# A change to a kernel

A Trainium2 kernel in raw Bass. Each change is traced through the code before it is run; then its result is given, and at the end why.

## The inputs

From the reference program:

~~~python
D_MODEL = 1024
BATCH = 1
SEQ = 256
DEPTH = 2
CHUNK = 64
N_MIXERS = 2
N_HEADS = 16
HEAD_DIM = D_MODEL // N_HEADS
IDX_HEADS = 8
IDX_DIM = 64
TOPK_MAX = 256
Q_BLOCK = 128
ATTN_SPLITS = (D_MODEL, 2 * D_MODEL, 3 * D_MODEL,
               3 * D_MODEL + IDX_HEADS * IDX_DIM,
               3 * D_MODEL + IDX_HEADS * IDX_DIM + IDX_DIM)
ATTN_PROJ = 3 * D_MODEL + IDX_HEADS * IDX_DIM + IDX_DIM + IDX_HEADS
SSM_WIDTH = D_MODEL
SSM_GROUP = 16
SSM_GROUPS = SSM_WIDTH // SSM_GROUP
SSM_STATE = 64
SSM_GROUP_BLOCK = 16
D_FF = 2816
CONV_WIDTH = 3
EPS = 1e-6
kernel_name = 'hybrid_dsa_s5_convffn_adaln'
_drawn_inputs = setup_inputs
def setup_inputs(seed: int = 0) -> dict:
    key = jax.random.key(seed)
    ks = jax.random.split(key, 24)
    f32 = jnp.float32
    n_attn = (DEPTH + 1) // 2
    n_ssm = DEPTH // 2
    G, P, GS = SSM_GROUPS, SSM_STATE, SSM_GROUP
    def nrm(k, shape, std):
        return std * jax.random.normal(k, shape, f32)
    lam_im_base = math.pi * jnp.arange(P, dtype=f32)
    return {
        'x': nrm(ks[0], (BATCH, SEQ, D_MODEL), 1.0),
        'c': nrm(ks[1], (BATCH, D_MODEL), 1.0),
        'mod_w': nrm(ks[2], (DEPTH, D_MODEL, 6 * D_MODEL), 0.5 * D_MODEL ** -0.5),
        'mod_b': nrm(ks[3], (DEPTH, 6 * D_MODEL), 0.02),
        'norm_mix_g': 1.0 + nrm(ks[4], (DEPTH, D_MODEL), 0.02),
        'norm_ffn_g': 1.0 + nrm(ks[5], (DEPTH, D_MODEL), 0.02),
        'attn_w_in': nrm(ks[6], (n_attn, D_MODEL, ATTN_PROJ), D_MODEL ** -0.5),
        'attn_w_out': nrm(ks[7], (n_attn, D_MODEL, D_MODEL), D_MODEL ** -0.5),
        'ssm_w_in': nrm(ks[8], (n_ssm, D_MODEL, SSM_WIDTH), D_MODEL ** -0.5),
        'ssm_lam_re': -0.5 + nrm(ks[9], (n_ssm, G, P), 0.01),
        'ssm_lam_im': lam_im_base + nrm(ks[10], (n_ssm, G, P), 0.01),
        'ssm_log_dt': jax.random.uniform(ks[11], (n_ssm, G), f32,
                                         minval=math.log(1e-3), maxval=math.log(1e-1)),
        'ssm_b_re': nrm(ks[12], (n_ssm, G, P, GS), (2.0 * GS) ** -0.5),
        'ssm_b_im': nrm(ks[13], (n_ssm, G, P, GS), (2.0 * GS) ** -0.5),
        'ssm_c_re': nrm(ks[14], (n_ssm, G, GS, P), 0.5),
        'ssm_c_im': nrm(ks[15], (n_ssm, G, GS, P), 0.5),
        'ssm_d': nrm(ks[16], (n_ssm, G, GS), 1.0),
        'ssm_w_glu': nrm(ks[17], (n_ssm, SSM_WIDTH, 2 * D_MODEL), SSM_WIDTH ** -0.5),
        'ffn_w_up': nrm(ks[18], (DEPTH, D_MODEL, 2 * D_FF), D_MODEL ** -0.5),
        'ffn_conv_w': nrm(ks[19], (DEPTH, CONV_WIDTH, 2 * D_FF), CONV_WIDTH ** -0.5),
        'ffn_conv_b': nrm(ks[20], (DEPTH, 2 * D_FF), 0.02),
        'ffn_w_down': nrm(ks[21], (DEPTH, D_FF, D_MODEL), D_FF ** -0.5),
        'final_g': 1.0 + nrm(ks[22], (D_MODEL,), 0.02),
    }
def setup_inputs(seed=0):
    import zlib
    import numpy as np
    out = dict(_drawn_inputs(seed))
    spreads = {}
    factors = {'norm_mix_g': 2.717,
     'norm_ffn_g': 6.643,
     'ssm_lam_re': 200.0,
     'ffn_conv_b': 7.192,
     'final_g': 24.568,
     'ssm_lam_im': 64.0,
     'ssm_log_dt': 64.0,
     'ssm_b_re': 64.0,
     'ssm_b_im': 64.0,
     'ssm_c_re': 64.0,
     'ssm_c_im': 64.0}
    for name, (base, spread) in spreads.items():
        noise = np.random.default_rng([zlib.crc32(name.encode()), seed]).standard_normal(out[name].shape)
        drawn = base * np.exp(spread * noise) if base else spread * noise
        out[name] = __import__('jax').numpy.asarray(drawn.astype(out[name].dtype))
    for name, factor in factors.items():
        out[name] = (out[name] * factor).astype(out[name].dtype)
    return out
~~~

## The kernel

This version passes the check below. Parts that the changes do not touch are left out, as marked.

~~~python
from contextlib import ExitStack
import numpy as np
import concourse.bass as bass
from concourse import mybir
from concourse.bass import ds
F32 = mybir.dt.float32
F32R = mybir.dt.float32r
ALU = mybir.AluOpType
ACT = mybir.ActivationFunctionType
AX = mybir.AxisListType
P = 128
D = 1024
KT = D // P
T = 256
HEADS, HD = 16, 64
PAIRS = HEADS // 2
IH = 8
KEEP = T // 4
FF = 2816
FT = FF // P
EPS = 1e-6
RAW, SPL = 6, 3
N_IN = 30
N_OUT = KT
N_FFN = 3 * FT
N_SIN = KT
N_GLU = 2 * KT
W_IN = 0
W_OUT = W_IN + N_IN
W_FFN0 = W_OUT + N_OUT
W_SIN = W_FFN0 + N_FFN
W_GLU = W_SIN + N_SIN
W_FFN1 = W_GLU + N_GLU
N_SLOTS = W_FFN1 + N_FFN
S_KI, S_WI, S_QI, S_Q, S_K, S_V = 0, 1, 2, 6, 14, 22
CH = 6 * D // 512
MS = 4
LCH = 4
NJ = T // LCH
PR = 32
TWO_PI = 6.283185307179586
ROUND = 12582912.0
C1, C2 = 6.28125, 0.0019350051879882812
C3 = TWO_PI - C1 - C2
NEG = -3.0e38
TAKEN = -3.3e38
MASKED = -1.0e30
PRM = ["lr", "li", "ldt", "dt", "th", "mag", "sin", "cos", "are", "aim", "cre", "cim", "rho", "frac",
       "t0", "t1", "t2", "t3"]
PRM_IN = 3
def build(nc, t):
    with ExitStack() as ctx:
        def sb(name, shape, dt=F32):
            return ctx.enter_context(nc.sbuf_tensor(name, shape, dt))
        def sem(name):
            return ctx.enter_context(nc.semaphore(name))
        x = sb("x", [P, KT, T])
        hh = sb("hh", [P, KT, T], F32R)
        hl = sb("hl", [P, KT, T], F32R)
# ... lines 60 to 69 left out
        ident = sb("ident", [P, P])
        ones = sb("ones", [P, P])
# ... lines 72 to 74 left out
        conv = sb("conv", [P, 2, 4, 2 * FT])
        modc = sb("modc", [P, 2 * 48])
        modb = sb("modb", [P, 2 * 48])
        gains = sb("gains", [P, 5, KT])
        amul = sb("amul", [P, 4, KT])
        dcol = sb("dcol", [P, KT])
        rstd = sb("rstd", [P, T])
        jrow = sb("jrow", [P, NJ])
        slope = sb("slope", [P, HEADS])
        epsc = sb("epsc", [P, 1])
        zrow = sb("zrow", [1, 512], mybir.dt.bfloat16)
        tmp = tmp8[:].rearrange("p (k t) -> p k t", k=KT)
        def carve(cursor, n):
            a = arena[:, cursor[0]:cursor[0] + n]
            cursor[0] += n
            return a
# ... lines 91 to 133 left out
        def pr(name):
            return prm[:, PRM.index(name), :]
        acc = ctx.enter_context(nc.psum_tensor("acc", [P, 4, 512], F32))
        up = ctx.enter_context(nc.psum_tensor("up", [P, 2, 512], F32))
        gv = ctx.enter_context(nc.psum_tensor("gv", [P, 512], F32))
        misc = ctx.enter_context(nc.psum_tensor("misc", [P, 512], F32))
        cond_in = sem("cond_in")
        small_in = sem("small_in")
        x_in = sem("x_in")
        w_loaded = [sem(f"w_loaded{j}") for j in range(RAW)]
        m_loaded = [sem(f"m_loaded{j}") for j in range(MS)]
        hi_ready, lo_ready, slot_used = sem("hi_ready"), sem("lo_ready"), sem("slot_used")
        mod_used = sem("mod_used")
        gm_ready = sem("gm_ready")
        cols_done = sem("cols_done")
        mod_col = sem("mod_col")
        amul_ready = sem("amul_ready")
        set_up = sem("set_up")
        cond_ready = sem("cond_ready")
        prm_v, prm_a = sem("prm_v"), sem("prm_a")
        x_upd = sem("x_upd")
        sq_ready, ssum, rt_ready, rstd_ready, hp_ready = (
            sem("sq_ready"), sem("ssum"), sem("rt_ready"), sem("rstd_ready"), sem("hp_ready"))
        act_hi, act_lo = sem("act_hi"), sem("act_lo")
        qkv_ready = sem("qkv_ready")
        idx_done, idx_relu, idx_acc = sem("idx_done"), sem("idx_relu"), sem("idx_acc")
        wit_ready = sem("wit_ready")
        sel = sem("sel")
        stage_ready, s_done, v_ready, bias_ready, sp_ready, mx_ready = (
# ... lines 163 to 180 left out
        N_SMALL = 11
        N_SSM = 4
        block = ctx.enter_context(nc.Block())
        @block.sync
        def _(sp_):
            def load_w(n, i=0, free=True):
                if free:
                    sp_.wait_ge(lo_ready, n + RAW * i - RAW + 1)
                sp_.dma_start(raw[:, n % RAW, :], t["w"][n + RAW * i, :, :]).then_inc(w_loaded[n % RAW], 16)
            def load_m(c, i=0):
                for s in range(MS):
                    if not (isinstance(c, int) and isinstance(i, int) and c + i == 0):
                        sp_.wait_ge(mod_used, (c + i - 1) * MS + s + 1)
                    sp_.dma_start(mraw[:, s, :], t["mw"][(c + i) * MS + s, :, :]).then_inc(m_loaded[s], 16)
            sp_.dma_start(craw[:], t["cond"]).then_inc(cond_in, 16)
            sp_.dma_start(modb[:], t["modb"]).then_inc(small_in, 16)
            load_m(0)
            for k in range(0, KT, 2):
                sp_.dma_start(x[:, k:k + 2, :], t["x"][:, k:k + 2, :]).then_inc(x_in, 16)
            load_m(1)
            for dst, name in ((ident[:], "ident"), (ones[:], "ones"), (prm[:, 0:PRM_IN, :], "prm"),
                              (conv[:], "conv"), (gains[:], "gains"), (dcol[:], "dcol"), (jrow[:], "jrow"),
                              (slope[:], "slope"), (epsc[:], "epsc"), (ndist, "ndist")):
                sp_.dma_start(dst, t[name]).then_inc(small_in, 16)
            load_m(2)
            load_m(3)
            for n in range(RAW):
                load_w(n, free=False)
            load_m(4)
            with sp_.Fori(0, 4) as i:
                for n in range(RAW, 2 * RAW):
                    load_w(n, i)
            for n in range(W_OUT, W_OUT + RAW):
                load_w(n)
            with sp_.Fori(0, 7) as i:
                load_m(5, i)
            load_w(W_OUT + 6)
            load_w(W_OUT + 7)
            for n in range(W_FFN0, W_FFN0 + RAW):
                load_w(n)
            load_m(CH)
            with sp_.Fori(0, 9) as i:
                for n in range(W_FFN0 + RAW, W_FFN0 + 2 * RAW):
                    load_w(n, i)
                load_m(CH + 1, i)
            for n in range(W_FFN0 + 10 * RAW, W_FFN0 + 11 * RAW):
                load_w(n)
            load_m(2 * CH - 2)
            for n in range(W_SIN, W_SIN + 3):
                load_w(n)
            load_m(2 * CH - 1)
            first = W_SIN + 3
            loops = (N_SLOTS - first) // RAW
            with sp_.Fori(0, loops) as i:
                for n in range(first, first + RAW):
                    load_w(n, i)
            for n in range(first + RAW * loops, N_SLOTS):
                load_w(n)
            for m in range(KT):
                sp_.wait_ge(fin_ready, m + 1)
                sp_.dma_start(t["out"][:, m, :], tmp[:, m, :]).then_inc(out_done, 16)
            sp_.wait_ge(out_done, 16 * KT)
        @block.tensor
        def _(pe):
            def three(out, n, cols, xh, xl, first, last, skip=False):
                w_h, w_l = whi[:, n % SPL, cols:cols + P], wlo[:, n % SPL, cols:cols + P]
                pe.matmul(out, w_h, xh, start=first, stop=False, skip_group_check=skip)
                pe.matmul(out, w_h, xl, start=False, stop=False, skip_group_check=skip)
                return pe.matmul(out, w_l, xh, start=False, stop=last, skip_group_check=skip)
            def project(out, n, i=0, phase=None):
                pe.wait_ge(lo_ready, n + RAW * i + 1)
                for k in range(KT):
                    if phase is not None:
                        pe.wait_ge(act_lo, KT * phase + k + 1)
                    mm = three(out, n, k * P, hh[:, k, :], hl[:, k, :], k == 0, k == KT - 1)
                mm.then_inc(slot_used, 1)
            def gemv(c, i=0):
                if not (isinstance(i, int) and c + i == 0):
                    pe.wait_ge(gm_ready, c + i)
                for s in range(MS):
                    pe.wait_ge(m_loaded[s], 16 * (c + i + 1))
                    for kk in range(2):
                        k = 2 * s + kk
                        j = k % 4
                        mm = pe.matmul(gv[32 * j:32 * j + 1, :], cond[:, k:k + 1], mraw[:, s, kk * 512:kk * 512 + 512],
                                       start=(k < 4), stop=(k >= 4))
                    mm.then_inc(mod_used, 1)
            def columns(c, i=0):
                pe.wait_ge(gm_ready, c + i + 1)
                if not (isinstance(i, int) and c + i == 0):
                    pe.wait_ge(mod_col, c + i)
                for q in range(4):
                    mm = pe.matmul(misc[:, q:q + 1], gm[:, q * P:(q + 1) * P], ones[:, 0:1], start=True, stop=True)
                mm.then_inc(cols_done, 1)
            def sum_squares(norm, chunks):
                if chunks:
                    pe.wait_ge(mod_col, chunks)
                for k in range(KT):
                    pe.wait_ge(sq_ready, KT * norm + k + 1)
                    mm = pe.matmul(misc[:, 256:512], ones[:], tmp[:, k, :], start=(k == 0), stop=(k == KT - 1))
                mm.then_inc(ssum, 1)
            pe.wait_ge(set_up, 2)
            pe.wait_ge(cond_ready, 1)
            gemv(0)
            pe.wait_ge(small_in, 16 * N_SMALL)
            for c in range(1, 4):
                gemv(c)
                columns(c - 1)
            columns(3)
            sum_squares(0, 4)
            for n in range(RAW):
                if n >= 2:
                    pe.wait_ge(qkv_ready, n - 1)
                project(up[:, n % 2, 0:T], n, phase=0 if n == 0 else None)
            pe.wait_ge(qkv_ready, RAW)
            pe.wait_ge(rt_ready, 1)
            for qt in range(2):
                mm = pe.transpose(misc[:, qt * P:(qt + 1) * P], qkv[:, S_WI, qt * P:(qt + 1) * P], ident[:])
            mm.then_inc(idx_done, 1)
            for step, (qt, keys) in enumerate(((1, T), (0, P))):
                if step:
                    pe.wait_ge(idx_relu, 1)
                for h in range(IH):
                    r = HD * (h % 2)
                    mm = pe.matmul(acc[:, h % 4, (h // 4) * T:(h // 4) * T + keys],
                                   qkv[r:r + HD, S_QI + h // 2, qt * P:(qt + 1) * P], qkv[r:r + HD, S_KI, 0:keys],
                                   start=True, stop=True)
                mm.then_inc(idx_done, 1)
            with pe.Fori(1, N_IN // RAW) as i:
                for n in range(RAW):
# ... lines 311 to 316 left out
                def scores(a):
                    pe.wait_ge(stage_ready, 3 * (2 * i + a + 1))
                    pe.wait_ge(act_lo, KT + 2 * i + a - 1)
                    for e in range(2):
                        r = HD * e
                        pe.matmul(acc[:, 2 * a + e, 0:T], stage[r:r + HD, a, 0, P:T], stage[r:r + HD, a, 1, :],
                                  start=True, stop=True)
                        pe.matmul(acc[:, 2 * a + e, T:T + P], stage[r:r + HD, a, 0, 0:P], stage[r:r + HD, a, 1, 0:P],
                                  start=True, stop=True)
                    for kt in range(2):
                        mm = pe.transpose(acc[:, 2 * a + kt, 384:512], stage[:, a, 2, kt * P:(kt + 1) * P], ident[:])
                    mm.then_inc(s_done, 1)
                def turn(a):
                    pe.wait_ge(p_ready, 4 * (2 * i + a + 1))
                    if a:
                        pe.wait_ge(tr_out, 2 * i + 1)
                    for e in range(2):
                        for b, src in ((0, T), (1, 0), (2, P)):
                            mm = pe.transpose(up[:, e, b * P:(b + 1) * P], sp[:, a, e, src:src + P], ident[:])
                    mm.then_inc(tr_done, 1)
                def values(a):
                    pe.wait_ge(tr_out, 2 * i + a + 1)
                    for e in range(2):
                        o = acc[HD * e:HD * e + HD, 2 * a, :]
                        pe.matmul(o[:, 0:T], vsb[:, a, 0, HD * e:HD * e + HD], pt[:, a, e, 0:T], start=True, stop=False)
                        mm = pe.matmul(o[:, P:T], vsb[:, a, 1, HD * e:HD * e + HD], pt[:, a, e, T:T + P],
                                       start=False, stop=True)
                    mm.then_inc(pv_done, 1)
# ... lines 345 to 352 left out
                columns(5, 2 * i)
                values(1)
            for m in range(KT):
                if m >= 4:
                    pe.wait_ge(x_upd, m - 3)
                project(acc[:, (m + 1) % 4, 0:T], W_OUT + m, phase=1 if m == 0 else None)
            sum_squares(1, CH)
            def ffn_phase(layer, base, phase):
                def up_step(par, n_v, i=0, phase=None):
                    project(up[:, par, 0:T], n_v, i, phase)
                    project(up[:, par, T:2 * T], n_v + 1, i)
                def down_step(par, n, i, s, last=False):
                    pe.wait_ge(lo_ready, n + RAW * i + 1)
                    pe.wait_ge(a_lo, FT * layer + s + 1)
                    for m in range(KT):
                        mm = three(acc[:, m // 2, (m % 2) * T:(m % 2 + 1) * T], n, m * P, ah[:, par, :], al[:, par, :],
                                   False, last, skip=True)
                    mm.then_inc(slot_used, 1)
                up_step(0, base, phase=phase)
                up_step(1, base + 2)
                for b in range(4):
                    pe.matmul(acc[:, b, :], zrow[:, 0:P], zrow[:], start=True, stop=True, skip_group_check=True)
                with pe.Fori(0, 10) as i:
                    if layer == 0:
                        gemv(CH, i)
                    for h in range(2):
                        n = base + 4 + 3 * h
                        down_step(h, n, i, 2 * i + h)
                        pe.wait_ge(conv_s, 4 * (FT * layer + 2 * i + h + 1))
                        up_step(h, n + 1, i)
                        if layer == 0 and h == 0:
                            columns(CH, i)
                if layer == 0:
                    gemv(2 * CH - 2)
                down_step(0, base + 64, 0, 20)
                if layer == 0:
                    columns(2 * CH - 2)
                down_step(1, base + 65, 0, 21, last=True)
                if layer == 0:
                    gemv(2 * CH - 1)
                    columns(2 * CH - 1)
            ffn_phase(0, W_FFN0, 2)
            sum_squares(2, 2 * CH)
            pe.wait_ge(pw, PW_TAB)
            for mt in range(KT):
                for q in range(4):
                    pair = mt * 4 + q
                    for r in range(2):
                        mm = pe.matmul(up[32 * q:32 * q + 32, mt // 4, (mt % 4) * P:(mt % 4 + 1) * P],
                                       bpow[:, r, pair, LCH - 1, :], cpow[:, :, r, pair * 32:pair * 32 + 32],
                                       start=(r == 0), stop=(r == 1))
            mm.then_inc(k_done, 1)
            pe.wait_ge(mod_col, 2 * CH)
            pe.wait_ge(rt_ready, 3)
            def transpose_b(mt):
                if mt:
                    pe.wait_ge(bt_act, mt)
                    pe.wait_ge(bt_dve, mt)
                for r, bank in ((0, gv), (1, misc)):
                    for q in range(4):
                        mm = pe.transpose(bank[:, q * P:(q + 1) * P], bpow_r[:, r, (4 * mt + q) * P:(4 * mt + q + 1) * P],
                                          ident[:])
                mm.then_inc(bt_done, 1)
            def stack_u(mt):
                pe.wait_ge(u_ready, mt + 1)
                for q in range(4):
                    for l in range(LCH):
                        mm = pe.matmul(acc[32 * l:32 * l + 32, mt % 2, T + q * NJ:T + (q + 1) * NJ],
                                       ident[:, 32 * q:32 * q + 32], u[:, mt, :, l], start=True, stop=True)
                mm.then_inc(st_done, 1)
            def inject(mt):
                pe.wait_ge(bt_act, mt + 1)
                pe.wait_ge(bt_dve, mt + 1)
                pe.wait_ge(st_ready, mt + 1)
                if mt >= 2:
                    pe.wait_ge(v_read, 2 * mt - 2)
                for r in range(2):
                    for q in range(4):
                        c = (4 * mt + q) * P
                        mm = pe.matmul(acc[:, 2 + mt % 2, (2 * q + r) * NJ:(2 * q + r + 1) * NJ],
                                       bpow_r[:, r, c:c + P], ust[:, mt % 2, q, :], start=True, stop=True)
                mm.then_inc(v_done, 1)
            def lags(mt):
                if mt == 0:
                    pe.wait_ge(k_out, 4)
                if mt >= 2:
                    pe.wait_ge(yv_ready, mt - 1)
                y = up[:, mt % 2, 0:T].rearrange("p (j l) -> p j l", l=LCH)
                for lag in range(LCH):
                    pe.matmul(y[:, :, lag:LCH], kbd[:, mt, lag, :], u[:, mt, :, 0:LCH - lag],
                              start=(lag == 0), stop=False, skip_group_check=True)
            def emit(mt):
# ... lines 445 to 448 left out
                for l in range(LCH):
                    for r in range(2):
                        for q in range(4):
                            pair = mt * 4 + q
                            mm = pe.matmul(y[32 * q:32 * q + 32, :, l], cpow[:, (l + 1) % 4, r, pair * 32:pair * 32 + 32],
                                           hst[:, r, q, :], start=False, stop=(l == LCH - 1 and r == 1),
                                           skip_group_check=True)
                mm.then_inc(y_done, 1)
            for m in range(KT + 2):
                if m < KT:
                    if m >= 2:
                        pe.wait_ge(st_ready, m - 1)
                    project(acc[:, m % 2, 0:T], W_SIN + m, phase=3 if m == 0 else None)
                    transpose_b(m)
                if 1 <= m <= KT:
                    inject(m - 1)
                    lags(m - 1)
                if m >= 2:
                    emit(m - 2)
                if m < KT:
                    stack_u(m)
            for m in range(KT):
                for g in range(2):
                    if m >= 2:
                        pe.wait_ge(glu_s, m - 1)
                    project(acc[:, 2 * (m % 2) + g, 0:T], W_GLU + 2 * m + g, phase=4 if m == 0 and g == 0 else None)
            sum_squares(3, 2 * CH)
            ffn_phase(1, W_FFN1, 5)
            sum_squares(4, 2 * CH)
        @block.scalar
        def _(act):
            def split_hi(n, i=0, ring=True):
                act.wait_ge(w_loaded[n % RAW], 16 * (n // RAW + 1 + i))
                if ring:
                    act.wait_ge(slot_used, n + RAW * i - SPL + 1)
                act.activation(whi[:, n % SPL, :], raw[:, n % RAW, :], ACT.Copy).then_inc(hi_ready, 1)
            def row_out(c, i=0):
                act.wait_ge(mod_used, MS * (c + i + 1))
                if not (isinstance(i, int) and c + i == 0):
                    act.wait_ge(cols_done, c + i)
                act.activation(gm[:], gv[:], ACT.Copy).then_inc(gm_ready, 1)
            def square(norm, k):
                if norm == 0:
                    if k % 2 == 0:
                        act.wait_ge(x_in, 64)
                else:
                    act.wait_ge(x_upd, KT * (norm - 1) + k + 1)
                act.activation(tmp[:, k, :], x[:, k, :], ACT.Square).then_inc(sq_ready, 1)
            def root(norm):
                act.wait_ge(ssum, norm + 1)
                act.activation(rstd[:], misc[:, 256:512], ACT.Sqrt, scale=1.0 / D, bias=epsc[:, 0:1]).then_inc(rt_ready, 1)
            def norm_hi(norm, phase, sh):
                for k in range(KT):
                    act.wait_ge(hp_ready, KT * norm + k + 1)
                    act.activation(hh[:, k, :], tmp[:, k, :], ACT.Identity, bias=modc[:, sh + k:sh + k + 1]).then_inc(act_hi, 1)
            act.wait_ge(cond_in, 16)
            act.activation(cond[:], craw[:], ACT.Silu).then_inc(cond_ready, 1)
# ... lines 506 to 537 left out
            with act.Fori(0, PAIRS // 2) as i:
# ... lines 539 to 545 left out
                def turned(a):
                    act.wait_ge(tr_done, 2 * i + a + 1)
                    act.activation(pt[:, a, :, :], up[:, :, 0:384], ACT.Copy).then_inc(tr_out, 1)
                def out_hi(a):
                    act.wait_ge(pv_done, 2 * i + a + 1)
                    act.activation(hh_f[:, ds((2 * i + a) * T, T)], acc[:, 2 * a, 0:T], ACT.Copy).then_inc(act_hi, 1)
                row_out(4, 2 * i)
                turned(0)
                row_out(5, 2 * i)
                turned(1)
                out_hi(0)
                out_hi(1)
            for m in range(KT):
                split_hi(W_OUT + m + SPL)
                square(1, m)
            root(1)
            norm_hi(1, 2, 24)
            def ffn_phase(layer, base):
                def chain_a(par, s, need):
                    act.wait_ge(slot_used, need)
                    for e in range(2):
                        act.activation(cb[:, par, e, :], up[:, par, e * T:(e + 1) * T], ACT.Identity,
                                       scale=conv[:, layer, 2, ds(s + e * FT, 1)],
                                       bias=conv[:, layer, 3, ds(s + e * FT, 1)]).then_inc(tap, 1)
                def chain_b(par, s, cnt, down_used=None):
                    act.wait_ge(conv_s, 4 * (cnt + 1))
                    act.activation(sg[:, par, :], cb[:, par, 1, :], ACT.Silu).then_inc(sg_ready, 1)
                    act.wait_ge(am, cnt + 1)
                    if down_used is not None:
                        act.wait_ge(slot_used, down_used)
                    act.activation(ah[:, par, :], ab[:, par, :], ACT.Copy).then_inc(a_hi, 1)
                off = FT * layer
                chain_a(0, 0, base + 2)
                split_hi(base + 3)
                chain_b(0, 0, off)
                split_hi(base + 4)
                split_hi(base + 5)
                with act.Fori(0, 10) as i:
                    for h in range(2):
                        par = 1 - h
                        chain_a(par, 2 * i + 1 + h, base + 4 + 3 * h + RAW * i)
                        if layer == 0 and h == 0:
                            row_out(CH, i)
                        split_hi(base + 6 + 3 * h, i)
                        chain_b(par, 2 * i + 1 + h, off + 2 * i + 1 + h, base + 2 + 3 * h + RAW * i)
                        split_hi(base + 7 + 3 * h, i)
                        split_hi(base + 8 + 3 * h, i)
                chain_a(1, FT - 1, base + 64)
                if layer == 0:
                    row_out(2 * CH - 2)
                chain_b(1, FT - 1, off + FT - 1, base + 62)
                if layer == 0:
                    act.wait_ge(pw, PW_TAB)
                    act.activation(tab, tab, ACT.Sin, scale=TWO_PI * (1 - 2 ** -23)).then_inc(tab_ready, 1)
                    row_out(2 * CH - 1)
            ffn_phase(0, W_FFN0)
            for n in range(SPL):
                split_hi(W_SIN + n)
            for k in range(KT):
                square(2, k)
            root(2)
            norm_hi(2, 3, 48)
            act.wait_ge(k_done, 1)
            act.wait_ge(kz, 1)
            for q in (1, 3):
                rows = slice(32 * q, 32 * q + 32)
                act.activation(kbd[rows, :, :, 32 * q:32 * q + 32],
                               up[rows, :, :].rearrange("p b (m l n) -> p (b m) l n", m=4, l=LCH),
                               ACT.Copy).then_inc(k_out, 1)
            def gelu(mt):
                act.wait_ge(yv_ready, mt + 1)
                act.activation(yg[:, mt, :], yv[:, mt % 2, :], ACT.Gelu_apprx_tanh).then_inc(yg_ready, 1)
            def hi(mt):
                act.wait_ge(yg_ready, mt + 1)
                act.activation(hh[:, mt, :], yg[:, mt, :], ACT.Copy).then_inc(act_hi, 1)
            for m in range(KT + 2):
                if m < KT:
# ... lines 623 to 656 left out
        def _(dve):
            def split_lo(n, i=0):
                dve.wait_ge(hi_ready, n + RAW * i + 1)
                dve.tensor_tensor(wlo[:, n % SPL, :], raw[:, n % RAW, :], whi[:, n % SPL, :].bitcast(F32),
                                  ALU.subtract).then_inc(lo_ready, 1)
            def col_out(c, i=0):
                dve.wait_ge(cols_done, c + i + 1)
                dve.tensor_tensor(modc[:, ds(4 * (c + i), 4)], misc[:, 0:4], modb[:, ds(4 * (c + i), 4)],
                                  ALU.add).then_inc(mod_col, 1)
            def scale_columns(norm, sc):
                dve.wait_ge(mod_col, (sc + 8) // 4)
                dve.scalar_tensor_tensor(amul[:, norm, :], modc[:, sc:sc + KT], 1.0, gains[:, norm, :],
                                         ALU.add, ALU.mult).then_inc(amul_ready, 1)
            def normalise(norm):
                dve.wait_ge(rt_ready, norm + 1)
                dve.reciprocal(rstd[:], rstd[:]).then_inc(rstd_ready, 1)
                dve.wait_ge(rstd_ready, norm + 1)
            def norm_out(norm, phase, sh):
                normalise(norm)
                dve.wait_ge(amul_ready, norm + 1)
                def scaled(k):
                    dve.scalar_tensor_tensor(tmp[:, k, :], x[:, k, :], amul[:, norm, k:k + 1], rstd[:],
                                             ALU.mult, ALU.mult).then_inc(hp_ready, 1)
                def low(k):
                    dve.wait_ge(act_hi, KT * phase + k + 1)
                    dve.scalar_tensor_tensor(hl[:, k, :], tmp[:, k, :], modc[:, sh + k:sh + k + 1],
                                             hh[:, k, :].bitcast(F32), ALU.add, ALU.subtract).then_inc(act_lo, 1)
                scaled(0)
                scaled(1)
                for k in range(KT):
                    low(k)
                    if k + 2 < KT:
                        scaled(k + 2)
            dve.memset(gv[:], 0.0).then_inc(set_up, 1)
            dve.memset(zrow[:], 0.0).then_inc(set_up, 1)
            dve.wait_ge(small_in, 16 * N_SMALL)
            for c in range(4):
                col_out(c)
            scale_columns(0, 8)
            for n in range(SPL):
                split_lo(n)
            norm_out(0, 0, 0)
            for n in range(RAW):
                split_lo(n + SPL)
            dve.wait_ge(idx_done, 1)
            dve.tensor_scalar(wit, misc[:, 0:T].rearrange("p (q n) -> p q n", q=2)[:, :, 0:IH], float(IH) ** -0.5, None,
# ... lines 703 to 718 left out
            def step(ins):
                ins.then_inc(prm_v, 1)
                np_[0] += 1
                dve.wait_ge(prm_v, np_[0])
# ... lines 723 to 774 left out
            with dve.Fori(0, PAIRS // 2) as i:
# ... lines 776 to 798 left out
                for a in range(2):
# ... lines 800 to 802 left out
                    dve.tensor_tensor(hl_f[:, ds((2 * i + a) * T, T)], acc[:, 2 * a, 0:T],
                                      hh_f[:, ds((2 * i + a) * T, T)].bitcast(F32), ALU.subtract).then_inc(act_lo, 1)
            scale_columns(1, 32)
            dve.wait_ge(mod_col, CH)
            def residual(psum, k, gate):
                dve.scalar_tensor_tensor(x[:, k, :], psum, modc[:, gate + k:gate + k + 1], x[:, k, :],
                                         ALU.mult, ALU.add).then_inc(x_upd, 1)
            for m in range(KT):
                split_lo(W_OUT + m + SPL)
                dve.wait_ge(slot_used, W_OUT + m + 1)
                residual(acc[:, (m + 1) % 4, 0:T], m, 16)
            norm_out(1, 2, 24)
            def ffn_phase(layer, base):
                def conv_rest(par, s, cnt):
                    dve.wait_ge(tap, 2 * (cnt + 1))
                    for back in range(2):
                        for e in range(2):
                            if back:
                                dve.wait_ge(conv_s, 4 * cnt + e + 1)
                            w = conv[:, layer, 1 - back, ds(s + e * FT, 1)]
                            dve.scalar_tensor_tensor(cb[:, par, e, 1 + back:T], up[:, par, e * T:e * T + T - 1 - back], w,
                                                     cb[:, par, e, 1 + back:T], ALU.mult, ALU.add).then_inc(conv_s, 1)
                def gate(par, cnt):
                    dve.wait_ge(sg_ready, cnt + 1)
                    dve.tensor_tensor(ab[:, par, :], sg[:, par, :], cb[:, par, 0, :], ALU.mult).then_inc(am, 1)
                def low(par, cnt):
                    dve.wait_ge(a_hi, cnt + 1)
                    dve.tensor_tensor(al[:, par, :], ab[:, par, :], ah[:, par, :].bitcast(F32),
                                      ALU.subtract).then_inc(a_lo, 1)
                off = FT * layer
                conv_rest(0, 0, off)
                split_lo(base + 3)
                gate(0, off)
                low(0, off)
                split_lo(base + 4)
                split_lo(base + 5)
                with dve.Fori(0, 10) as i:
                    for h in range(2):
                        par = 1 - h
                        cnt = off + 2 * i + 1 + h
                        conv_rest(par, 2 * i + 1 + h, cnt)
                        split_lo(base + 6 + 3 * h, i)
                        gate(par, cnt)
                        low(par, cnt)
                        if layer == 0 and h == 1:
                            col_out(CH, i)
                        split_lo(base + 7 + 3 * h, i)
                        split_lo(base + 8 + 3 * h, i)
                conv_rest(1, FT - 1, off + FT - 1)
                gate(1, off + FT - 1)
                low(1, off + FT - 1)
                if layer == 0:
                    col_out(2 * CH - 2)
                dve.wait_ge(slot_used, base + N_FFN)
                for k in range(KT):
                    residual(acc[:, k // 2, (k % 2) * T:(k % 2 + 1) * T], k, 48 * layer + 40)
            ffn_phase(0, W_FFN0)
            col_out(2 * CH - 1)
            scale_columns(2, 48 + 8)
            scale_columns(3, 48 + 32)
            for n in range(SPL):
                split_lo(W_SIN + n)
            norm_out(2, 3, 48)
            dve.wait_ge(k_done, 1)
            dve.wait_ge(kz, 1)
            for q in (0, 2):
                rows = slice(32 * q, 32 * q + 32)
                dve.tensor_copy(kbd[rows, :, :, 32 * q:32 * q + 32],
                                up[rows, :, :].rearrange("p b (m l n) -> p (b m) l n", m=4, l=LCH)).then_inc(k_out, 1)
            dve.wait_ge(tab_ready, 1)
            def turn_in(mt):
# ... lines 874 to 893 left out
            def skip(mt):
                dve.wait_ge(y_done, mt + 1)
                if mt >= 2:
                    dve.wait_ge(yg_ready, mt - 1)
                dve.scalar_tensor_tensor(yv[:, mt % 2, :], ffn[:, mt * T:(mt + 1) * T], dcol[:, mt:mt + 1],
                                         up[:, mt % 2, 0:T], ALU.mult, ALU.add).then_inc(yv_ready, 1)
            def low(mt):
                dve.wait_ge(act_hi, 4 * KT + mt + 1)
                dve.tensor_tensor(hl[:, mt, :], yg[:, mt, :], hh[:, mt, :].bitcast(F32),
                                  ALU.subtract).then_inc(act_lo, 1)
# ... lines 904 to 914 left out
            for m in range(KT):
                split_lo(W_GLU + 2 * m + SPL)
                dve.wait_ge(sig_ready, m + 1)
                dve.tensor_tensor(ab[:, m % 2, :], sg[:, m % 2, :], acc[:, 2 * (m % 2), 0:T], ALU.mult).then_inc(glu_s, 1)
                split_lo(W_GLU + 2 * m + 1 + SPL)
                dve.wait_ge(glu_s, m + 1)
                dve.scalar_tensor_tensor(x[:, m, :], ab[:, m % 2, :], modc[:, 64 + m:65 + m], x[:, m, :],
                                         ALU.mult, ALU.add).then_inc(x_upd, 1)
            norm_out(3, 5, 48 + 24)
            ffn_phase(1, W_FFN1)
            normalise(4)
            for k in range(KT):
                dve.scalar_tensor_tensor(tmp[:, k, :], x[:, k, :], gains[:, 4, k:k + 1], rstd[:],
                                         ALU.mult, ALU.mult).then_inc(fin_ready, 1)
        @block.gpsimd
        def _(pool):
            pool.wait_ge(qkv_ready, N_IN)
            for a in range(2):
                for j, s in enumerate((S_Q, S_K, S_V)):
# ... lines 934 to 940 left out
            def step(ins):
                ins.then_inc(pw, 1)
                cnt[0] += 1
                pool.wait_ge(pw, cnt[0])
            def wide(name):
                return pr(name).unsqueeze(2).broadcast_to([P, PR, 32])
            def w3(a):
                return a.rearrange("p (n c) -> p n c", c=32)
            def b_at(k):
                return bpow[:, :, :, LCH - 1 - k, :]
            def c_at(k):
                return cpow[:, k].rearrange("p r (n c) -> p r n c", c=32)
            def times(dst, src, re, im, minus_im):
                ops = (ALU.subtract, ALU.add) if not minus_im else (ALU.add, ALU.subtract)
                step(pool.tensor_tensor(w3(t1), src[:, 0], wide(re), ALU.mult))
                step(pool.tensor_tensor(w3(t2), src[:, 1], wide(im), ALU.mult))
                step(pool.tensor_tensor(dst[:, 0], w3(t1), w3(t2), ops[0]))
                step(pool.tensor_tensor(w3(t1), src[:, 1], wide(re), ALU.mult))
                step(pool.tensor_tensor(w3(t2), src[:, 0], wide(im), ALU.mult))
                step(pool.tensor_tensor(dst[:, 1], w3(t1), w3(t2), ops[1]))
# ... lines 961 to 1004 left out
PRM_SIN = 18
PRM_STEPS = 35
PW_TAB = 4 * 6 + 1 + 3 * 6 + 6
PW_ALL = PW_TAB + 6
def _weights(a):
    k, m = a.shape
    return a.reshape(k // P, P, m // P, P).transpose(2, 1, 0, 3).reshape(m // P, P, k * P // P)
def _ffn_weights(up, down):
    u, d = _weights(up), down.reshape(FT, P, D)
    order = [u[0], u[FT], u[1], u[FT + 1]]
    for s in range(2, FT):
        order += [d[s - 2], u[s], u[FT + s]]
    return order + [d[FT - 2], d[FT - 1]]
def _columns(a):
    a = a.reshape(*a.shape[:-1], a.shape[-1] // P, P)
    return np.moveaxis(a, -1, 0)
def _pairs(a):
    return a.reshape(PR, 2, 64).transpose(1, 2, 0).reshape(P, PR)
def _blocks(a):
    out = np.zeros((2, 64, PR, 2, 16), a.dtype)
    v = a.reshape(PR, 2, 64, 16)
    for g in range(2):
        out[g, :, :, g, :] = v[:, g].transpose(1, 0, 2)
    return out.reshape(P, 1024)
# ... lines 1029 to 1068 left out
def kernel(**inputs):
# ... lines 1070 to 1074 left out
    for name, a in layout(given).items():
        a = np.ascontiguousarray(a)
        arrays[f"in_{name}"] = a
        tensors[name] = nc.dram_tensor(f"in_{name}", a.shape, mybir.dt.from_np(a.dtype), kind="ExternalInput").ap()
    tensors["out"] = nc.dram_tensor("out_0", (P, KT, T), F32, kind="ExternalOutput").ap()
# ... lines 1080 to 1084 left out
~~~

## The check

Each version is built for the chip and then run in the instruction-level simulator with its race detector on. The run must end, and the outputs must be finite and agree with the reference within bounds. A version can fail by a data race, a semaphore race, a deadlock, NaN or inf, wrong values, a read of memory that it has not written, or a refusal by the build. The simulator fills memory that was never written with NaN and refuses most reads of bytes that still belong to an earlier tile.

## Change 1, to the kernel above

~~~diff
--- before.py
+++ after.py
@@ -78,7 +78,8 @@
         gains = sb("gains", [P, 5, KT])
         amul = sb("amul", [P, 4, KT])
         dcol = sb("dcol", [P, KT])
-        rstd = sb("rstd", [P, T])
+        rt = sb("rt", [P, 2])
+        diag = sb("diag", [P, 2, P])
         jrow = sb("jrow", [P, NJ])
         slope = sb("slope", [P, HEADS])
         epsc = sb("epsc", [P, 1])
@@ -137,6 +138,8 @@
         up = ctx.enter_context(nc.psum_tensor("up", [P, 2, 512], F32))
         gv = ctx.enter_context(nc.psum_tensor("gv", [P, 512], F32))
         misc = ctx.enter_context(nc.psum_tensor("misc", [P, 512], F32))
+        diag_ready, rstd_ready = sem("diag_ready"), sem("rstd_ready")
+        fold_done = sem("fold_done")
         cond_in = sem("cond_in")
         small_in = sem("small_in")
         x_in = sem("x_in")
@@ -152,8 +155,8 @@
         cond_ready = sem("cond_ready")
         prm_v, prm_a = sem("prm_v"), sem("prm_a")
         x_upd = sem("x_upd")
-        sq_ready, ssum, rt_ready, rstd_ready, hp_ready = (
-            sem("sq_ready"), sem("ssum"), sem("rt_ready"), sem("rstd_ready"), sem("hp_ready"))
+        sq_ready, ssum, rt_ready, ri_norm, hp_ready = (
+            sem("sq_ready"), sem("ssum"), sem("rt_ready"), sem("ri_norm"), sem("hp_ready"))
         act_hi, act_lo = sem("act_hi"), sem("act_lo")
         qkv_ready = sem("qkv_ready")
         idx_done, idx_relu, idx_acc = sem("idx_done"), sem("idx_relu"), sem("idx_acc")
@@ -272,13 +275,30 @@
                 for q in range(4):
                     mm = pe.matmul(misc[:, q:q + 1], gm[:, q * P:(q + 1) * P], ones[:, 0:1], start=True, stop=True)
                 mm.then_inc(cols_done, 1)
-            def sum_squares(norm, chunks):
+            def open_bank(bank):
+                pe.matmul(bank, zrow[:, 0:P], zrow[:], start=True, stop=True, skip_group_check=True)
+            def project_two(outs, n, phase, opened=False):
+                pe.wait_ge(lo_ready, n + 2)
+                for k in range(KT):
+                    pe.wait_ge(act_lo, KT * phase + k + 1)
+                    for j in range(2):
+                        mm = three(outs[j], n + j, k * P, hh[:, k, :], hl[:, k, :], k == 0 and not opened,
+                                   k == KT - 1, skip=True)
+                        if k == KT - 1:
+                            mm.then_inc(slot_used, 1)
+            def norm(n, chunks):
                 if chunks:
                     pe.wait_ge(mod_col, chunks)
                 for k in range(KT):
-                    pe.wait_ge(sq_ready, KT * norm + k + 1)
-                    mm = pe.matmul(misc[:, 256:512], ones[:], tmp[:, k, :], start=(k == 0), stop=(k == KT - 1))
+                    pe.wait_ge(sq_ready, KT * n + k + 1)
+                    for h in range(2):
+                        mm = pe.matmul(up[:, h, 0:1], tmp[:, k, h * P:(h + 1) * P], ones[:, 0:1],
+                                       start=(k == 0), stop=(k == KT - 1))
                 mm.then_inc(ssum, 1)
+                for h in range(2):
+                    pe.wait_ge(diag_ready, 2 * n + h + 1)
+                    mm = pe.matmul(misc[:, T + h * P:T + (h + 1) * P], ones[:], diag[:, h, :], start=True, stop=True)
+                mm.then_inc(rstd_ready, 1)
             pe.wait_ge(set_up, 2)
             pe.wait_ge(cond_ready, 1)
             gemv(0)
@@ -287,13 +307,15 @@
                 gemv(c)
                 columns(c - 1)
             columns(3)
-            sum_squares(0, 4)
+            norm(0, 4)
             for n in range(RAW):
                 if n >= 2:
                     pe.wait_ge(qkv_ready, n - 1)
-                project(up[:, n % 2, 0:T], n, phase=0 if n == 0 else None)
+                if n == 0:
+                    project_two((up[:, 0, 0:T], up[:, 1, 0:T]), 0, 0)
+                elif n > 1:
+                    project(up[:, n % 2, 0:T], n)
             pe.wait_ge(qkv_ready, RAW)
-            pe.wait_ge(rt_ready, 1)
             for qt in range(2):
                 mm = pe.transpose(misc[:, qt * P:(qt + 1) * P], qkv[:, S_WI, qt * P:(qt + 1) * P], ident[:])
             mm.then_inc(idx_done, 1)
@@ -356,10 +378,10 @@
                 if m >= 4:
                     pe.wait_ge(x_upd, m - 3)
                 project(acc[:, (m + 1) % 4, 0:T], W_OUT + m, phase=1 if m == 0 else None)
-            sum_squares(1, CH)
+            norm(1, CH)
             def ffn_phase(layer, base, phase):
-                def up_step(par, n_v, i=0, phase=None):
-                    project(up[:, par, 0:T], n_v, i, phase)
+                def up_step(par, n_v, i=0):
+                    project(up[:, par, 0:T], n_v, i)
                     project(up[:, par, T:2 * T], n_v + 1, i)
                 def down_step(par, n, i, s, last=False):
                     pe.wait_ge(lo_ready, n + RAW * i + 1)
@@ -367,11 +389,14 @@
                     for m in range(KT):
                         mm = three(acc[:, m // 2, (m % 2) * T:(m % 2 + 1) * T], n, m * P, ah[:, par, :], al[:, par, :],
                                    False, last, skip=True)
+                        if last and m % 2 and m < KT - 1:
+                            mm.then_inc(fold_done, 1)
                     mm.then_inc(slot_used, 1)
-                up_step(0, base, phase=phase)
+                open_bank(up[:, 0, :])
+                project_two((up[:, 0, 0:T], up[:, 0, T:2 * T]), base, phase, opened=True)
                 up_step(1, base + 2)
                 for b in range(4):
-                    pe.matmul(acc[:, b, :], zrow[:, 0:P], zrow[:], start=True, stop=True, skip_group_check=True)
+                    open_bank(acc[:, b, :])
                 with pe.Fori(0, 10) as i:
                     if layer == 0:
                         gemv(CH, i)
@@ -392,7 +417,7 @@
                     gemv(2 * CH - 1)
                     columns(2 * CH - 1)
             ffn_phase(0, W_FFN0, 2)
-            sum_squares(2, 2 * CH)
+            norm(2, 2 * CH)
             pe.wait_ge(pw, PW_TAB)
             for mt in range(KT):
                 for q in range(4):
@@ -403,7 +428,6 @@
                                        start=(r == 0), stop=(r == 1))
             mm.then_inc(k_done, 1)
             pe.wait_ge(mod_col, 2 * CH)
-            pe.wait_ge(rt_ready, 3)
             def transpose_b(mt):
                 if mt:
                     pe.wait_ge(bt_act, mt)
@@ -458,7 +482,10 @@
                 if m < KT:
                     if m >= 2:
                         pe.wait_ge(st_ready, m - 1)
-                    project(acc[:, m % 2, 0:T], W_SIN + m, phase=3 if m == 0 else None)
+                    if m == 0:
+                        project_two((acc[:, 0, 0:T], acc[:, 1, 0:T]), W_SIN, 3)
+                    elif m > 1:
+                        project(acc[:, m % 2, 0:T], W_SIN + m)
                     transpose_b(m)
                 if 1 <= m <= KT:
                     inject(m - 1)
@@ -471,10 +498,13 @@
                 for g in range(2):
                     if m >= 2:
                         pe.wait_ge(glu_s, m - 1)
-                    project(acc[:, 2 * (m % 2) + g, 0:T], W_GLU + 2 * m + g, phase=4 if m == 0 and g == 0 else None)
-            sum_squares(3, 2 * CH)
+                    if m == 0 and g == 0:
+                        project_two((acc[:, 0, 0:T], acc[:, 1, 0:T]), W_GLU, 4)
+                    elif m > 0:
+                        project(acc[:, 2 * (m % 2) + g, 0:T], W_GLU + 2 * m + g)
+            norm(3, 2 * CH)
             ffn_phase(1, W_FFN1, 5)
-            sum_squares(4, 2 * CH)
+            norm(4, 2 * CH)
         @block.scalar
         def _(act):
             def split_hi(n, i=0, ring=True):
@@ -496,7 +526,7 @@
                 act.activation(tmp[:, k, :], x[:, k, :], ACT.Square).then_inc(sq_ready, 1)
             def root(norm):
                 act.wait_ge(ssum, norm + 1)
-                act.activation(rstd[:], misc[:, 256:512], ACT.Sqrt, scale=1.0 / D, bias=epsc[:, 0:1]).then_inc(rt_ready, 1)
+                act.activation(rt[:], up[:, :, 0], ACT.Sqrt, scale=1.0 / D, bias=epsc[:, 0:1]).then_inc(rt_ready, 1)
             def norm_hi(norm, phase, sh):
                 for k in range(KT):
                     act.wait_ge(hp_ready, KT * norm + k + 1)
@@ -556,8 +586,8 @@
                 out_hi(0)
                 out_hi(1)
             for m in range(KT):
+                square(1, m)
                 split_hi(W_OUT + m + SPL)
-                square(1, m)
             root(1)
             norm_hi(1, 2, 24)
             def ffn_phase(layer, base):
@@ -599,11 +629,11 @@
                     act.activation(tab, tab, ACT.Sin, scale=TWO_PI * (1 - 2 ** -23)).then_inc(tab_ready, 1)
                     row_out(2 * CH - 1)
             ffn_phase(0, W_FFN0)
-            for n in range(SPL):
-                split_hi(W_SIN + n)
             for k in range(KT):
                 square(2, k)
             root(2)
+            for n in range(SPL):
+                split_hi(W_SIN + n)
             norm_hi(2, 3, 48)
             act.wait_ge(k_done, 1)
             act.wait_ge(kz, 1)
@@ -669,13 +699,15 @@
                                          ALU.add, ALU.mult).then_inc(amul_ready, 1)
             def normalise(norm):
                 dve.wait_ge(rt_ready, norm + 1)
-                dve.reciprocal(rstd[:], rstd[:]).then_inc(rstd_ready, 1)
+                dve.reciprocal(rt[:], rt[:]).then_inc(ri_norm, 1)
+                dve.wait_ge(ri_norm, norm + 1)
+                for h in range(2):
+                    dve.tensor_scalar(diag[:, h, :], ident[:], rt[:, h:h + 1], None, ALU.mult).then_inc(diag_ready, 1)
+            def norm_out(norm, phase, sh):
+                dve.wait_ge(amul_ready, norm + 1)
                 dve.wait_ge(rstd_ready, norm + 1)
-            def norm_out(norm, phase, sh):
-                normalise(norm)
-                dve.wait_ge(amul_ready, norm + 1)
                 def scaled(k):
-                    dve.scalar_tensor_tensor(tmp[:, k, :], x[:, k, :], amul[:, norm, k:k + 1], rstd[:],
+                    dve.scalar_tensor_tensor(tmp[:, k, :], x[:, k, :], amul[:, norm, k:k + 1], misc[:, T:2 * T],
                                              ALU.mult, ALU.mult).then_inc(hp_ready, 1)
                 def low(k):
                     dve.wait_ge(act_hi, KT * phase + k + 1)
@@ -693,6 +725,7 @@
             for c in range(4):
                 col_out(c)
             scale_columns(0, 8)
+            normalise(0)
             for n in range(SPL):
                 split_lo(n)
             norm_out(0, 0, 0)
@@ -808,9 +841,12 @@
                 dve.scalar_tensor_tensor(x[:, k, :], psum, modc[:, gate + k:gate + k + 1], x[:, k, :],
                                          ALU.mult, ALU.add).then_inc(x_upd, 1)
             for m in range(KT):
-                split_lo(W_OUT + m + SPL)
                 dve.wait_ge(slot_used, W_OUT + m + 1)
                 residual(acc[:, (m + 1) % 4, 0:T], m, 16)
+                if m < KT - 1:
+                    split_lo(W_OUT + m + SPL)
+            normalise(1)
+            split_lo(W_OUT + KT - 1 + SPL)
             norm_out(1, 2, 24)
             def ffn_phase(layer, base):
                 def conv_rest(par, s, cnt):
@@ -853,13 +889,17 @@
                 low(1, off + FT - 1)
                 if layer == 0:
                     col_out(2 * CH - 2)
-                dve.wait_ge(slot_used, base + N_FFN)
                 for k in range(KT):
+                    if k < KT - 2:
+                        dve.wait_ge(fold_done, 3 * layer + k // 2 + 1)
+                    else:
+                        dve.wait_ge(slot_used, base + N_FFN)
                     residual(acc[:, k // 2, (k % 2) * T:(k % 2 + 1) * T], k, 48 * layer + 40)
             ffn_phase(0, W_FFN0)
             col_out(2 * CH - 1)
             scale_columns(2, 48 + 8)
             scale_columns(3, 48 + 32)
+            normalise(2)
             for n in range(SPL):
                 split_lo(W_SIN + n)
             norm_out(2, 3, 48)
@@ -920,11 +960,13 @@
                 dve.wait_ge(glu_s, m + 1)
                 dve.scalar_tensor_tensor(x[:, m, :], ab[:, m % 2, :], modc[:, 64 + m:65 + m], x[:, m, :],
                                          ALU.mult, ALU.add).then_inc(x_upd, 1)
+            normalise(3)
             norm_out(3, 5, 48 + 24)
             ffn_phase(1, W_FFN1)
             normalise(4)
+            dve.wait_ge(rstd_ready, 5)
             for k in range(KT):
-                dve.scalar_tensor_tensor(tmp[:, k, :], x[:, k, :], gains[:, 4, k:k + 1], rstd[:],
+                dve.scalar_tensor_tensor(tmp[:, k, :], x[:, k, :], gains[:, 4, k:k + 1], misc[:, T:2 * T],
                                          ALU.mult, ALU.mult).then_inc(fin_ready, 1)
         @block.gpsimd
         def _(pool):
~~~

### Trace

1. The hunks in order.
 - SBUF: `rstd` [128,256] goes; `rt` [128,2] and `diag` [128,2,128] come, about the same bytes.
 - Semaphores: `diag_ready` and `fold_done` are added, `rstd_ready` now belongs to PE, `ri_norm` to DVE.
 - PE: `open_bank`, `project_two` and `norm` are added; `norm` sums into `up[:, h, 0:1]` and broadcasts into `misc[:, 256:512]`.
 - PE: slots 0 and 1 of QKV, FFN, SIN and GLU are paired; two waits on `rt_ready` go.
 - PE: `down_step` with `last` increments `fold_done` at m = 1, 3, 5.
 - ACT: `root` reads `up[:, :, 0]`; `square(1, m)` and the SIN splits move.
 - DVE: `normalise` builds `diag`; `scaled` and the final scaling read `misc`; residuals wait on `fold_done`; some splits move.

2. Values. `pe.matmul(up[:, h, 0:1], tmp[:, k, h * P:(h + 1) * P], ones[:, 0:1], ...)` gives token h*128+p on partition p, summed over 128 rows and eight k. The two halves are in banks `up` 0 and 1, so the interleaved starts do not clear each other's bits. `root` makes rt[p,h], DVE inverts it, and `diag[:, h, :]` is ident times that column. `ones.T @ diag` then places the value of token j in column j of every partition. Half h goes to columns 256+128h, and `misc[:, T:2 * T]` is exactly that range.

3. Operand legality. `scaled` has x in SBUF, a [P,1] scalar in SBUF and one tensor in PSUM; the Trainium skill's PSUM page allows VectorE one tensor input from PSUM. `root` reads fp32 across two banks at stride 512, as `turned` already reads both `up` banks. `tensor_scalar` on `diag` is all SBUF. `ident`, `ones` and `epsc` arrive under `small_in`: modb plus ten, 11 transfers, matching N_SMALL.

4. Can PE overwrite `up` while ACT reads it in `root`? After `ssum`, PE writes only `misc` until `diag_ready` 2n+2. DVE reaches that after `rt_ready` n+1. The QKV pair, `open_bank` and the SSM kernel matmuls all follow `norm`, so they are ordered.

5. Can `norm` overwrite `up` before earlier readers finish? For norm 1, `values` waited on `tr_out` through 8. For norms 2 and 4, the last `down_step` waits `a_lo` FT*layer+22, which follows `am`, `sg_ready` and `conv_s`. For norm 3, GLU waits `act_lo` through 40, and `low` there follows `yg_ready` and `yv_ready`. Norm 0 is the first use.

6. The removed `rt_ready` waits guarded `misc`; the reader is now DVE in `scaled`. Norm 0: the transposes into `misc` follow `project_two`, which waits `act_lo` 1..8; the eighth comes from `low(7)`, which needs `act_hi` 8, which needs `hp_ready` 8 from `scaled(7)`. Norm 2: `transpose_b(0)` follows `act_lo` 32, with the same chain; the kernel matmuls before it touch only `up`. Norms 1 and 3: the next `misc` write is in the FFN or never, after `act_lo` 24 or 48. Norm 4 has no PE work after it. The chain is through semaphores, not queue order.

7. `columns` in `misc[:, 0:4]` against `norm`: norm 0 waits `mod_col` 4, norm 1 waits 12, the others 24, so `col_out` has read. DVE reads the broadcast only after `rstd_ready` n+1, issued on the h=1 matmul; PE matmuls complete in program order.

8. Reuse of small buffers. `rt` is rewritten by ACT after the next `ssum`, behind x updates that DVE issued after its diag build. `diag` is rewritten after DVE had waited for the preceding `rstd_ready`. `tmp` is overwritten by `scaled` only after `rstd_ready`, past every PE read of the squares. In `normalise`, `ri_norm` separates the reciprocal from its use.

9. Accumulation in `project_two`. QKV, SIN and GLU use two different banks, each with its own start at k=0. FFN puts both outputs in bank `up` 0: `open_bank` writes zeros over 512 columns on all 128 partitions and sets the bits, and `opened=True` makes every start false. Both sums therefore accumulate from zero. `zrow` was set before `set_up` 2.

10. Slots and counts. `project_two` needs n and n+1 of three slots; `slot_used` receives two increments at k=7, j=0 then j=1, each after that slot's last read. Trips: QKV n=0 does both, n=1 nothing, n=2 waits `qkv_ready` 1. SIN m=1 skips the projection but still transposes; GLU m=0, g=1 falls through both arms. Counts remain one per slot. `acc` bank 1 is filled early, but the next PE write there is `stack_u(1)`, behind `u_ready` 2.

11. Deadlock in W_OUT? DVE m=0 waits `slot_used` for slot 30, whose weights were split earlier; residual 0 lets ACT square, then split slot 33; DVE then splits 33, while PE has 31 and 32. At m=7 ACT squares, splits slot 40 on `slot_used` 38, then roots; DVE waits in `normalise(1)` without blocking that. The sync load of slot 40 needs `lo_ready` 35. FFN needs `lo_ready` 40 and slots 38, 39 are split by DVE m=5, 6. This moves.

12. Norms 0, 2 and 3. ACT's SIN splits follow `root(2)` and precede `norm_hi`; DVE's follow `normalise(2)`; PE's norm needs no weights. `col_out(23)` precedes `normalise(2)`, satisfying PE's `mod_col` 24. For norm 0 part of the ACT order is left out, but its unchanged splits past slot 2 need `slot_used`, so cannot precede the root that allows the first projection. GLU needs `lo_ready` W_GLU+2, both issued in the SIN phase by the unchanged lookahead of three.

13. `fold_done` gives three per layer: layer 0 waits 1,1,2,2,3,3, layer 1 4,4,5,5,6,6, then `slot_used`. After m=1 both halves of `acc` bank 0 are final, while PE writes bank 1; banks stay disjoint. Early squares write `tmp`; in layer 0 ACT's `row_out(23)` is behind the last down step anyway. Layer 1's early squares overwrite `tmp`, whose last printed readers, `low` of norm 3, are ordered through `x_upd`.

14. Left partly out: emit, turn_in, kernel, layout and some ACT lines; no verdict rests on them. The riskiest access is DVE's prolonged read of `misc[:, T:2 * T]` in norms 0 and 2, closed by `pe.wait_ge(act_lo, KT * phase + k + 1)`. No fault was found; the forecast is a pass.

Verdict before the run: it passes the check (chance of passing: 85 in 100).

### Result

The version passed the check.

## Why change 1 passed

A near version failed with a data race:

~~~text
PsumBankConflict: PSUM bank conflict (core 0): DVE READ(acc) and the earlier PE WRITE(acc) both use PSUM bank 0, partitions 0-31, and nothing orders them: the earlier instruction is PE instruction #2940 and engine DVE is only synchronized with PE instructions through #2937.
Prior Instruction I-1702 :  PE Matmult out=[dt.float32@acc_set+256:[[2048, 128], [1, 256]]] in=[dt.float32r@ah_set+256:[[512, 128], [1, 256]], dt.float32r@wlo_set+1152:[[3072, 128], [1, 128]]] start_tensor_calc=False stop_tensor_calc=True tile_size=(128, 128) tile_position=(0, 0)  update:S[fold_done]++1
[cut]
~~~

From that version to this one (the hunks that bear on the fault; 3 others are left out):

~~~diff
--- before.py
+++ after.py
@@ -387,11 +390,12 @@
                         mm = three(acc[:, m // 2, (m % 2) * T:(m % 2 + 1) * T], n, m * P, ah[:, par, :], al[:, par, :],
                                    False, last, skip=True)
-                        if last and m < KT - 1:
+                        if last and m % 2 and m < KT - 1:
                             mm.then_inc(fold_done, 1)
                     mm.then_inc(slot_used, 1)
-                project_two((up[:, 0, 0:T], up[:, 0, T:2 * T]), base, phase)
+                open_bank(up[:, 0, :])
+                project_two((up[:, 0, 0:T], up[:, 0, T:2 * T]), base, phase, opened=True)
                 up_step(1, base + 2)
                 for b in range(4):
-                    pe.matmul(acc[:, b, :], zrow[:, 0:P], zrow[:], start=True, stop=True, skip_group_check=True)
+                    open_bank(acc[:, b, :])
                 with pe.Fori(0, 10) as i:
                     if layer == 0:
@@ -887,6 +891,6 @@
                     col_out(2 * CH - 2)
                 for k in range(KT):
-                    if k < KT - 1:
-                        dve.wait_ge(fold_done, (KT - 1) * layer + k + 1)
+                    if k < KT - 2:
+                        dve.wait_ge(fold_done, 3 * layer + k // 2 + 1)
                     else:
                         dve.wait_ge(slot_used, base + N_FFN)
~~~

The easiest place to break was the last `down_step`, where DVE starts folding finished columns of `acc` while PE is still writing later ones. Two outputs share each bank: `acc[:, m // 2, (m % 2) * T:(m % 2 + 1) * T]`. The guard has two halves. PE increments only on odd m, `if last and m % 2 and m < KT - 1`, and DVE waits for `3 * layer + k // 2 + 1`. So `fold_done` counts finished banks, and m=2 and later write other banks. Columns 6 and 7 wait for `slot_used` at `base + N_FFN`, after PE's last write.

The near version incremented after every m below 7 and waited for `(KT - 1) * layer + k + 1`. Its message gives a PE write at `acc_set+256`, the m=1 half of bank 0, as PE instruction #2940, with DVE synchronized only through #2937. With three matmuls per m, #2937 is the last of m=0. The DVE reader is likely `residual` for k=0; the message does not name it. The columns are disjoint, but the bank is shared.

The deciding rule is in the message, and the Trainium skill's PSUM page agrees: two engines may not use one bank and quadrant at once, whatever the address.

On a chip. No chip run of this version is shown, and a pass in the simulator leaves that open.

The trace in hindsight. The forecast was right. Step 13 decided it: three increments per layer, waits 1,1,2,2,3,3 and then 4,4,5,5,6,6, both halves of a bank final before DVE reads, and `slot_used` for the last two. Those numbers recount correctly, and the pass settles the bank separation on the simulator.

One step holds a false clause. Step 6 says "Norms 1 and 3: the next `misc` write is in the FFN or never". After norm 3 the next write is the broadcast of `norm(4, 2 * CH)` into `misc[:, T + h * P:...]`. It comes after `act_lo` 48, so the conclusion stands.

Step 12 partly rested on left-out ACT lines for norm 0, and on left-out lines for the GLU splits, so step 14's "no verdict rests on them" goes too far.

To carry over. When a consumer is moved to start on partial results of a PSUM accumulation, check that each semaphore step marks the bank and quadrant as finished by PE, not only the columns that will be read, or that PE waits for the reader before it writes there again.
